# A change to a kernel

A Trainium2 kernel in Tile. Each change is traced through the code before it is run; then its result is given, and at the end why.

## The inputs

From the reference program:

~~~python
D_MODEL = 2048
BATCH = 1
SEQ = 256
DEPTH = 2
MEM_LEN = 256
D_BRANCH = 1024
N_BRANCH = 4
S5_GROUP = 16
S5_GROUPS = D_BRANCH // S5_GROUP
S5_STATE = 64
ML_HEADS = 4
ML_HEAD_DIM = D_BRANCH // ML_HEADS
ML_CHUNK = 128
ML_CONV = 4
DA_HEADS = 8
DA_HEAD_DIM = 64
DA_V_DIM = 2 * DA_HEAD_DIM
DA_BLOCK = 128
XA_HEADS = 4
XA_HEAD_DIM = D_BRANCH // XA_HEADS
ROPE_THETA = 10000.0
EPS = 1e-6
IN_SPLITS = (D_BRANCH, D_BRANCH,
             D_BRANCH, D_BRANCH, D_BRANCH, D_BRANCH, D_BRANCH,
             ML_HEADS, ML_HEADS,
             D_BRANCH, D_BRANCH, D_BRANCH, D_BRANCH,
             D_BRANCH, D_BRANCH,
             N_BRANCH * D_MODEL)
D_IN = sum(IN_SPLITS)
kernel_name = 'hybrid_s5_mlstm_diffattn_memxattn'
_first_inputs = setup_inputs
_narrow_inputs = setup_inputs
~~~

The reference program's inputs, by name, type and shape:

~~~text
x: float32 [1, 256, 2048]
mem: float32 [1, 256, 2048]
g_pre: float32 [2, 2048]
w_in: float32 [2, 2048, 21512]
s5_lam_re: float32 [2, 64, 64]
s5_lam_im: float32 [2, 64, 64]
s5_log_dt: float32 [2, 64]
s5_b_re: float32 [2, 64, 64, 16]
s5_b_im: float32 [2, 64, 64, 16]
s5_c_re: float32 [2, 64, 16, 64]
s5_c_im: float32 [2, 64, 16, 64]
s5_d: float32 [2, 1024]
s5_w_glu: float32 [2, 1024, 1024]
s5_b_glu: float32 [2, 1024]
ml_conv_w: float32 [2, 4, 2048]
ml_conv_b: float32 [2, 2048]
ml_b_i: float32 [2, 4]
ml_b_f: float32 [2, 4]
ml_norm_g: float32 [2, 1024]
da_lq1: float32 [2, 64]
da_lk1: float32 [2, 64]
da_lq2: float32 [2, 64]
da_lk2: float32 [2, 64]
da_subln_g: float32 [2, 128]
g_mem: float32 [2, 2048]
xa_w_kv: float32 [2, 2048, 2048]
w_branch: float32 [2, 4, 1024, 2048]
w_out: float32 [2, 2048, 2048]
g_post: float32 [2, 2048]
~~~

## The kernel

This version passes the check below. Parts that the changes do not touch are left out, as marked.

~~~python
import math
import numpy as np
import concourse.bass as bass
import concourse.tile as tile
from concourse import mybir
F32 = mybir.dt.float32
F32R = mybir.dt.float32r
I32 = mybir.dt.int32
AF = mybir.ActivationFunctionType
ALU = mybir.AluOpType
AX = mybir.AxisListType
PSUM = bass.MemoryType.PSUM
L = 2
# ... lines 14 to 27 left out
S5U, S5Z, MLQ, MLK, MLV, MLO, MLZ = 0, 1024, 2048, 3072, 4096, 5120, 6144
MLI, MLF, DAQ, DAK, DAV, DAZ, XAQ, XAZ, GATE = 7168, 7172, 7176, 8200, 9224, 10248, 11272, 12296, 13320
# ... lines 30 to 32 left out
for _name, _w in (("g_pre", 16), ("g_mem", 16), ("s5_d", 8), ("b_glu", 8), ("conv_w", 64), ("conv_b", 16),
# ... lines 34 to 37 left out
NCOL = _n
# ... lines 39 to 45 left out
def constants():
    c = np.zeros((128, NCONST), np.float32)
    def put(name, a):
        s, e = CONST[name]
        c[:, s:e] = a.reshape(128, e - s)
    p = np.arange(128)
    put("ident", np.eye(128, dtype=np.float32))
    put("iota", np.broadcast_to(np.arange(256, dtype=np.float32), (128, 256)))
    put("maskml", np.where(p[:, None] <= p[None, :], 0.0, NEG).astype(np.float32))
    md = np.zeros((128, 384), np.float32)
    md[:, 0:128] = md[:, 256:] = np.where(np.arange(128)[None, :] <= p[:, None], 0.0, NEG)
    put("maskda", md)
    put("ones", np.ones((128, 2), np.float32))
    inv = (1.0 / (np.float32(10000.0) ** (np.arange(0, 64, 2, dtype=np.float32) / np.float32(64)))).astype(np.float32)
    ang = np.arange(256, dtype=np.float32)[:, None] * inv[None, :]
    cs, sn = np.cos(ang).astype(np.float32), np.sin(ang).astype(np.float32)
    cc = np.concatenate([cs, cs], 1).reshape(2, 128, 64).transpose(1, 0, 2)
    ss = np.concatenate([-sn, sn], 1).reshape(2, 128, 64).transpose(1, 0, 2)
    put("cos", cc)
    put("sin", ss)
    return c
# ... lines 67 to 81 stand in the diff
    out["x"] = a["x"].reshape(256, D)
    out["mem"] = a["mem"].reshape(256, D)
# ... lines 84 to 92 stand in the diff
        s, e = COLS[name]
        cols[:, :, s:e] = v
    put("g_pre", a["g_pre"].reshape(L, 16, 128).transpose(0, 2, 1))
    put("g_mem", a["g_mem"].reshape(L, 16, 128).transpose(0, 2, 1))
    put("s5_d", a["s5_d"].reshape(L, 8, 128).transpose(0, 2, 1))
    put("b_glu", a["s5_b_glu"].reshape(L, 8, 128).transpose(0, 2, 1))
    put("conv_w", a["ml_conv_w"].reshape(L, 4, 16, 128).transpose(0, 3, 1, 2).reshape(L, 128, 64))
    put("conv_b", a["ml_conv_b"].reshape(L, 16, 128).transpose(0, 2, 1))
    put("ml_g", a["ml_norm_g"].reshape(L, 8, 128).transpose(0, 2, 1))
    put("da_g", a["da_subln_g"].reshape(L, 128, 1))
    for nm, k in (("b_i", "ml_b_i"), ("b_f", "ml_b_f")):
        s, e = COLS[nm]
        cols[:, 0:4, s] = a[k]
    put("lam_re", a["s5_lam_re"].reshape(L, 32, 128).transpose(0, 2, 1))
    put("lam_im", a["s5_lam_im"].reshape(L, 32, 128).transpose(0, 2, 1))
    put("log_dt", np.repeat(a["s5_log_dt"].reshape(L, 32, 2, 1), 64, axis=3).reshape(L, 32, 128).transpose(0, 2, 1))
    out["cols"] = cols
    bs = np.zeros((L, 8, 4, 2, 16, 2, 2, 64), np.float32)
    cs = np.zeros((L, 8, 2, 64, 4, 2, 2, 16), np.float32)
    for ri, (bn, cn) in enumerate((("s5_b_re", "s5_c_re"), ("s5_b_im", "s5_c_im"))):
        b = a[bn].reshape(L, 8, 4, 2, 64, 16)
        c = a[cn].reshape(L, 8, 4, 2, 16, 64)
        for gg in range(2):
            bs[:, :, :, gg, :, ri, gg, :] = b[:, :, :, gg].transpose(0, 1, 2, 4, 3)
            cs[:, :, gg, :, :, ri, gg, :] = c[:, :, :, gg].transpose(0, 1, 4, 2, 3)
    out["s5_b"] = bs.reshape(L, 8, 128, 2, 128)
    out["s5_c"] = cs.reshape(L, 8, 128, 4, 2, 32)
    out["lqk"] = np.stack([a["da_lq1"], a["da_lk1"], a["da_lq2"], a["da_lk2"]], axis=1).reshape(L, 256)
# ... lines 121 to 129 stand in the diff
    from contextlib import ExitStack
    with ExitStack() as ctx:
        def pool(name, bufs, **kw):
            return ctx.enter_context(tc.tile_pool(name=name, bufs=bufs, **kw))
        cp = pool("cp", 1)
        sp = pool("sp", 1)
        rawp = pool("rawp", 4)
        whp = pool("whp", LA + 1)
        wlp = pool("wlp", LA + 1)
        b8 = pool("b8", 14)
        t3 = pool("t3", 1)
        t2 = pool("t2", 6)
        t1 = pool("t1", 2)
        sm = pool("sm", 24)
        accp = pool("accp", 4, space=PSUM)
# ... lines 145 to 149 left out
        def C(name, *shape):
# ... lines 151 to 163 left out
        def act(out, in_, func, **kw):
            return S.activation(out=out, in_=in_, func=func, **kw)
        def tt(out, a, b, op):
            return V.tensor_tensor(out=out, in0=a, in1=b, op=op)
# ... lines 168 to 171 left out
        def stt(out, a, s, b, op0, op1):
            return V.scalar_tensor_tensor(out=out, in0=a, scalar=s, in1=b, op0=op0, op1=op1)
        A_, M_, S_, X_ = ALU.add, ALU.mult, ALU.subtract, ALU.max
        def big(name):
            return b8.tile([128, 2048], F32, name=name, tag="b8")
        def bigr(name):
            t = b8.tile([128, 8, 256], F32R, name=name, tag="b8")
            return t
        def acc():
            return accp.tile([128, 512], F32, name="acc", tag="acc")
# ... lines 182 to 185 left out
                nc.sync.dma_start(out=taps[name], in_=ap)
        stream = []
        def add_units(ap, n):
            s = len(stream)
            for u in range(n):
                stream.append(ap[u])
            return s
# ... lines 193 to 224 stand in the diff
            plan.append(pl)
        NU = len(stream)
        raw, hl = {}, {}
        pos = {"load": 0, "split": 0, "use": 0}
        def shape3(i):
            ap = stream[i]
            return [128] + list(ap.shape[1:])
        def do_load(i):
            r = rawp.tile(shape3(i), F32, name="raw", tag="raw")
            nc.sync.dma_start(out=r, in_=stream[i])
            raw[i] = r
        def do_split(i):
            r = raw.pop(i)
            if i >= NU - 2:
                hlt = b8.tile([128, 2, 2, 512], F32R, name="whl", tag="b8")
                h, lo = hlt[:, 0], hlt[:, 1]
            else:
                h = whp.tile(shape3(i), F32R, name="wh", tag="wh")
                lo = wlp.tile(shape3(i), F32R, name="wl", tag="wl")
            S.copy(out=h, in_=r)
            tt(lo, r, h, S_)
            hl[i] = (h, lo)
# ... lines 247 to 257 left out
        def bg_add(gen, rate=1.0, prio=1):
            b = {"g": gen, "rate": rate, "due": 0.0, "live": True, "prio": prio}
            bgs.append(b)
            bgs.sort(key=lambda e: e["prio"])
            return b
# ... lines 263 to 273 left out
        def bg_finish(b):
            while b["live"]:
                bg_one(b)
            if b in bgs:
                bgs.remove(b)
        def use(i):
            assert i == pos["use"], (i, pos)
            ahead(i)
            r = hl.pop(i)
# ... lines 283 to 286 left out
        def mm3(o, ah, al, bh, bl, start, stop):
            nc.tensor.matmul(o, lhsT=ah, rhs=bh, start=start, stop=False, skip_group_check=True)
            nc.tensor.matmul(o, lhsT=ah, rhs=bl, start=False, stop=False, skip_group_check=True)
            nc.tensor.matmul(o, lhsT=al, rhs=bh, start=False, stop=stop, skip_group_check=True)
        def mmf(o, lhsT, rhs, start, stop):
            nc.tensor.matmul(o, lhsT=lhsT, rhs=rhs, start=start, stop=stop, skip_group_check=True)
        def tr(o, i):
            nc.tensor.transpose(o, i, ident)
        def tok_group(first, nu, ah, al):
            o = [acc(), acc()]
            for u in range(nu):
                wh, wl = use(first + u)
                for k in range(2):
                    kb = 2 * u + k
                    for t in range(2):
                        sl = slice(t * 128, t * 128 + 128)
                        mm3(o[t], ah(kb)[:, sl], al(kb)[:, sl], wh[:, k], wl[:, k],
                            u == 0 and k == 0, u == nu - 1 and k == 1)
                used()
            return o
        def tok_group_tail(first, nu, ah, al, fin):
            o = [acc(), acc()]
            ws = {}
            def part(u, t):
                sl = slice(t * 128, t * 128 + 128)
                for k in range(2):
                    kb = 2 * u + k
                    wh, wl = ws[u]
                    mm3(o[t], ah(kb)[:, sl], al(kb)[:, sl], wh[:, k], wl[:, k], kb == 0, kb == 2 * nu - 1)
            tail = LA + 2
            for u in range(nu - tail):
                ws[u] = use(first + u)
                for t in range(2):
                    part(u, t)
                used()
            for u in range(nu - tail, nu):
                ws[u] = use(first + u)
                part(u, 0)
                used()
            for t in range(2):
                for u in range(nu - tail, nu):
# ... lines 328 to 345 stand in the diff
            y = sm.tile([128, n], F32, name="ry", tag="sm")
            q = sm.tile([128, n], F32, name="rz", tag="sm")
            ts(m, ss, scale, M_, EPS, A_)
            V.tensor_scalar(out=q.bitcast(I32), in0=m.bitcast(I32), scalar1=1, scalar2=None,
                            op0=ALU.logical_shift_right)
            V.tensor_scalar(out=y.bitcast(I32), in0=q.bitcast(I32), scalar1=-1.0, scalar2=float(0x5F3759DF),
                            op0=M_, op1=A_)
# ... lines 353 to 363 left out
        def mean_rs(src, rs, per=2):
            ss = sm.tile([128, 2], F32, name="ss", tag="sm")
            ssp = sm.tile([128, 2, 4], F32, name="ssq", tag="ssq", bufs=2)
            for t in range(2):
                for i in range(4):
                    jk = t2.tile([128, 512], F32, name="jk", tag="t2")
                    act(jk, src[t][:, i * 512:i * 512 + 512], AF.Square, accum_out=ssp[:, t, i:i + 1])
                    if i % per == per - 1:
                        yield
            V.tensor_reduce(out=ss, in_=ssp, axis=AX.X, op=A_)
# ... lines 374 to 380 stand in the diff
                for t in range(2):
# ... lines 382 to 390 stand in the diff
                for i in range(2):
                    for t in range(2):
                        d = 2 * j + i
                        tr(p[:, i * 256 + t * 128:i * 256 + t * 128 + 128], src[t][:, d * 128:d * 128 + 128])
                held[j] = p
# ... lines 396 to 410 stand in the diff
            for t in range(last + 1):
                for o, fn in sorted(stages, key=lambda e: -e[0]):
                    if t - o in starts:
                        fn(starts.index(t - o))
                yield
        def load_cols(l):
            c = sp.tile([128, NCOL], F32, name=f"cols{l}", tag=f"cols{l % 2}")
            nc.sync.dma_start(out=c, in_=cols[l])
            return c
        def mem_T(l, cl):
            mt = [big("memt"), big("memt")]
            for i in range(4):
                for t in range(2):
                    sl = slice(i * 512, i * 512 + 512)
                    nc.sync.dma_start(out=mt[t][:, sl], in_=mem[t * 128:(t + 1) * 128, sl])
# ... lines 426 to 434 stand in the diff
            yield from mean_rs(mt, mrs, 1)
            dg = t2.tile([128, 2, 128], F32, name="dg", tag="t2")
            for t in range(2):
                ts(dg[:, t], ident, mrs[:, t:t + 1], M_)
            yield
            yield
            yield
            p = ps()
            for t in range(2):
                mmf(p[:, t * 128:t * 128 + 128], ones2[:, 0:1].to_broadcast([128, 128]), dg[:, t], t == 0, True)
            yield
            act(mrb, p[:, 0:256], AF.Copy)
            yield
        def pcol(cl, name, i=0, rows=128):
            s = COLS[name][0] + i
            return cl[0:rows, s:s + 1]
        def exp_acc(x0, e, em1, w):
# ... lines 452 to 467 left out
            tt(k, k, k1, S_)
# ... lines 469 to 479 left out
        def s5_prep(l, cl, st):
            ws = [t2.tile([128, 16, 32], F32, name=f"s5w{i}", tag="t2") for i in range(2)]
# ... lines 482 to 489 left out
            lre_s, lim_s, ldt_s = (cl[:, COLS[n][0]:COLS[n][1]] for n in ("lam_re", "lam_im", "log_dt"))
            dt, lr, a, th = T("dt"), T("lr"), T("a"), T("th")
            yield from exp_acc(ldt_s, dt, None, ew)
# ... lines 493 to 551 left out
        def s5_gen(l, cl, st):
            r, phi, ph, plm, fr, fi = (st[n] for n in ("r", "phi", "ph", "plm", "fr", "fi"))
            blk, e = {}, {}
# ... lines 555 to 568 left out
                def f(i):
                    if k == 0 and i % 2 == 1 and i < 15:
                        bload(i // 2 + 1)
                    c = 2 * i + k
                    rr = t1.tile([128, 256], F32, name="rr", tag="t1")
                    pp = t1.tile([128, 256], F32, name="pp", tag="t1")
                    act(rr, iota, AF.Identity, scale=phi[:, c:c + 1], bias=c_magic)
                    act(pp, iota, AF.Identity, scale=ph[:, c:c + 1])
                    e["rp"] = rr, pp
                return f
            def t_b(k):
                def f(i):
                    if k == 0:
                        e["nb"] = t2.tile([128, 2, 256], F32, name="nb", tag="tab", bufs=2)
                    nb = e["nb"]
                    c = 2 * i + k
                    rr, pp = e["rp"]
                    stt(nb[:, k], rr, MAGIC, pp, S_, S_)
                    stt(nb[:, k], iota, plm[:, c:c + 1], nb[:, k], M_, A_)
                    if k == 1:
                        ts(nb, nb, -0.5, X_, 0.5, ALU.min)
# ... lines 590 to 609 left out
            def pair(k):
# ... lines 611 to 632 left out
                def f_mm(i):
                    pb = ps().rearrange("p (i t) -> p i t", i=2)
                    for ri in range(2):
                        nc.tensor.matmul(pb[:, ri], lhsT=e["bs"][:, ri], rhs=e["us"], start=ri == 0, stop=True,
                                         skip_group_check=True)
# ... lines 638 to 684 left out
        def da_gen(l, cl, qT, kT, v, z, yh, yl):
# ... lines 686 to 721 left out
            def s_exp(h):
# ... lines 723 to 725 left out
                for q in range(2):
                    sl = slice(0, 128) if q == 0 else slice(128, 384)
# ... lines 728 to 732 left out
            def s_mix(h):
# ... lines 734 to 741 left out
                for q in range(2):
                    sl = slice(0, 128) if q == 0 else slice(128, 384)
# ... lines 744 to 806 left out
        def ml_rows(cl, wif, hb, lb, st):
# ... lines 808 to 810 left out
            for kb in range(16):
                nc.tensor.matmul(ifp[0:100, 0:256], lhsT=wif[:, kb, 0:100], rhs=hb(kb), start=kb == 0, stop=False,
                                 skip_group_check=True)
                nc.tensor.matmul(ifp[0:36, 0:256], lhsT=wif[:, kb, 0:36], rhs=lb(kb), start=False, stop=kb == 15,
                                 skip_group_check=True)
            yield
            bi, bf = pcol(cl, "b_i", 0, 4), pcol(cl, "b_f", 0, 4)
            w = [t2.tile([4, 2, 256], F32, name=f"mlw{i}", tag="t2") for i in range(2)]
# ... lines 819 to 929 left out
        def xa_gen(l, qT, kT, v, z, yh, yl):
# ... lines 931 to 937 left out
            def s_max(h):
                mx = sm.tile([128, 2], F32, name="xamx", tag="sm")
                V.tensor_reduce(out=mx, in_=held[h]["p"], axis=AX.X, op=X_)
                ts(mx, mx, -0.0625, M_)
                held[h]["mx"] = mx
            def s_exp(h):
                e = held[h]
                den = sm.tile([128, 2], F32, name="xaden", tag="sm")
                s = t2.tile([128, 2, 256], F32, name="xas", tag="t2")
                for q in range(2):
                    act(s[:, q], e["p"][:, q], AF.Exp, scale=0.0625, bias=e["mx"][:, q:q + 1], accum_out=den[:, q:q + 1])
                e.update(s=s, den=den)
# ... lines 950 to 960 left out
            def a_cp(h):
                pT = t2.tile([128, 2, 256], F32, name="xapT", tag="t2")
                act(pT, held[h]["pt"], AF.Copy)
# ... lines 964 to 971 left out
            def y_f(h):
                y = t2.tile([128, 2, 256], F32, name="xay", tag="t2")
                tt(y, held[h]["po"], z[:, 2 * h:2 * h + 2], M_)
                held[h]["y"] = y
            def y_h(h):
                act(yh[:, 2 * h:2 * h + 2], held[h]["y"], AF.Copy)
            def y_l(h):
                tt(yl[:, 2 * h:2 * h + 2], held[h]["y"], yh[:, 2 * h:2 * h + 2], S_)
            yield from ticks(4, 8, [(0, s_mm), (1, s_max), (2, s_exp), (3, s_nrm), (5, a_T), (6, a_cp), (8, o_mm),
                                    (9, y_f), (10, y_h), (11, y_l)])
        xmid = dr.tile([256, D], F32, name="xmid")
        udr = dr.tile([8, 128, 256], F32, name="udr")
        ydr = dr.tile([8, 128, 256], F32, name="ydr")
        kdr = dr.tile([128, 2048], F32, name="kdr")
        vdr = dr.tile([128, 2048], F32, name="vdr")
# ... lines 987 to 991 left out
        def seq_gen(*gens):
            for g in gens:
                yield from g
        def evac(*fns):
            return bg_add(seq(*fns))
        def blk2(t):
            return t.rearrange("p (b t) -> p b t", b=2)
        cl = sp.tile([128, NCOL], F32, name="cols0", tag="cols0")
        mrs = sp.tile([128, 2], F32, name="mrs", tag="mrs")
        mrb = sp.tile([128, 256], F32, name="mrb", tag="mrb")
# ... lines 1002 to 1008 stand in the diff
                yield
            for t in range(2):
                nc.sync.dma_start(out=x_t[t], in_=x[t * 128:(t + 1) * 128])
            nc.sync.dma_start(out=cst[:, ie:], in_=consts[:, ie:])
            for _ in range(4):
                yield
        warm = t2.tile([128, 256], F32, name="warm", tag="t2")
        V.memset(warm, 0.0)
        def warmup(n):
            pw = ps()
            for _ in range(n):
                mmf(pw[:, 0:256], warm[:, 0:128], warm, True, True)
        warmup(4)
        next(mgen)
        next(mgen)
        warmup(2)
        bg_add(mgen)
        bg_add(mem_stats(mt))
        del mt
# ... lines 1028 to 1067 stand in the diff
            wif = b8.tile([128, 16, 128], F32R, name="wif", tag="b8")
            ifb = bg_add(if_split(l, wif))
            qT = big("daq").rearrange("p (h t) -> p h t", h=8)
            kT = big("dak").rearrange("p (h t) -> p h t", h=8)
            def rope_gen(o, dst, g):
                r = []
                for t in range(2):
                    pv = o[t].rearrange("p (a c d) -> p a c d", a=8, c=2)
                    cs = C("cos").rearrange("p (t d) -> p t d", t=2)[:, t]
                    sn = C("sin").rearrange("p (t d) -> p t d", t=2)[:, t]
                    a = t2.tile([128, 512], F32, name="ra", tag="t2")
                    b = t2.tile([128, 512], F32, name="rb", tag="t2")
                    tt(a.rearrange("p (a d) -> p a d", a=8), o[t].rearrange("p (a d) -> p a d", a=8),
                       cs.unsqueeze(1).to_broadcast([128, 8, 64]), M_)
                    bv = b.rearrange("p (a c d) -> p a c d", a=8, c=2)
                    for c in range(2):
                        tt(bv[:, :, c], pv[:, :, 1 - c],
                           sn[:, c * 32:c * 32 + 32].unsqueeze(1).to_broadcast([128, 8, 32]), M_)
# ... lines 1086 to 1096 left out
                for t in range(2):
                    act(dst[:, 4 * g:4 * g + 4, t * 128:t * 128 + 128], pq[t].rearrange("p (h t) -> p h t", h=4), AF.Copy)
                yield
            for c0, dst in ((DAQ, qT), (DAK, kT)):
                for g in range(2):
                    o = tok_group(pl["in", c0 + 512 * g], 8, hb, lb)
                    bg_add(rope_gen(o, dst, g))
            dv = big("dav").rearrange("p (t d) -> p t d", t=2)
            dz = big("daz").rearrange("p (t d) -> p t d", t=2)
            for g in range(2):
                for c0, dst, fn in ((DAV, dv, AF.Copy), (DAZ, dz, AF.Silu)):
                    o = tok_group(pl["in", c0 + 512 * g], 8, hb, lb)
                    if g == 0 and c0 == DAV:
                        yda = (bigr("ydah"), bigr("ydal"))
                        dab = bg_add(da_gen(l, cl, qT, kT, dv, dz, *yda))
                        s5b["rate"] = 0.7
                    evac(lambda o=o, g=g, dst=dst, fn=fn: [act(dst[:, t, g * 512:g * 512 + 512], o[t], fn) for t in range(2)])
            mlst = {}
            bg_add(ml_rows(cl, wif, hb, lb, mlst))
            mv = big("mlv").rearrange("p (t d) -> p t d", t=2)
            mg = big("mlg").rearrange("p (t d) -> p t d", t=2)
            def z_gen(o, g):
                zt = []
                for t in range(2):
                    zz = t2.tile([128, 512], F32, name="mlz", tag="t2")
                    act(zz, o[t], AF.Silu)
                    zt.append(zz)
                yield
                for t in range(2):
                    sl = slice(g * 512, g * 512 + 512)
                    stt(mg[:, t, sl], mg[:, t, sl], 1.0, zt[t], A_, M_)
                yield
            for c0, dst, fn in ((MLV, mv, AF.Copy), (MLO, mg, AF.Tanh), (MLZ, None, None)):
                for g in range(2):
                    o = tok_group(pl["in", c0 + 512 * g], 8, hb, lb)
                    if dst is None:
                        bg_add(z_gen(o, g))
                    else:
                        evac(lambda o=o, g=g, dst=dst, fn=fn: [
                            act(dst[:, t, g * 512:g * 512 + 512], o[t], fn, scale=0.5 if fn == AF.Tanh else 1.0)
# ... lines 1137 to 1170 stand in the diff
            bg_step()
            mlb_ = bg_add(ml_gen(l, cl, mlst, cq, ck, mv, mg, *yml))
            mg_t = [big("mrg"), big("mrg")]
            first = [True]
            def phase(b, y, last_cb=None):
                yhb, ylb = (lambda kb: y[0][:, kb]), (lambda kb: y[1][:, kb])
                def sig(o, gs):
                    for t in range(2):
                        gt = t2.tile([128, 512], F32, name="gt", tag="t2")
                        act(gt, o[t], AF.Tanh, scale=0.5)
                        gs.append(gt)
                def merge(o, gs, n, fst):
                    sl = slice(n * 512, n * 512 + 512)
                    for t in range(2):
                        if fst:
                            stt(mg_t[t][:, sl], gs[t], 1.0, o[t], A_, M_)
                        else:
                            stt(gs[t], gs[t], 1.0, o[t], A_, M_)
                            tt(mg_t[t][:, sl], mg_t[t][:, sl], gs[t], A_)
                for n in range(4):
                    gs = []
                    o = tok_group(pl["in", GATE + b * D + n * 512], 8, hb, lb)
                    evac(lambda o=o, gs=gs: sig(o, gs))
                    o = tok_group(pl["br", b, n], 4, yhb, ylb)
                    evac(lambda o=o, gs=gs, n=n, fst=first[0]: merge(o, gs, n, fst))
                    if last_cb:
                        last_cb(n)
                first[0] = False
# ... lines 1199 to 1239 stand in the diff
            def s5_cb(n):
                if n == 1:
                    bg_finish(s5b)
# ... lines 1243 to 1267 stand in the diff
                if n % 2 == 0:
                    th[n // 2] = bigr("th")
                    tl[n // 2] = bigr("tl")
                yield
                yield
                held = {}
                def m_T(i):
# ... lines 1275 to 1279 left out
                    held[i] = blk2(p)
                def m_h(i):
                    d = (4 * n + 2 * i) % 8
                    act(th[n // 2][:, d:d + 2], held[i], AF.Copy, scale=0.5)
                def m_l(i):
                    d = (4 * n + 2 * i) % 8
                    stt(tl[n // 2][:, d:d + 2], held[i], 0.5, th[n // 2][:, d:d + 2], M_, S_)
                yield from ticks(2, 1, [(0, m_T), (1, m_h), (1, m_l)])
# ... lines 1288 to 1294 stand in the diff
            o_t = [big("o"), big("o")]
            ssp = sp.tile([128, 2, 4], F32, name="ssp", tag="ssp")
            xr = []
            xsrc = x if l == 0 else xmid
            def o_evac(o, n, t):
                sl = slice(n * 512, n * 512 + 512)
                jk = t2.tile([128, 512], F32, name="jk", tag="t2")
                act(jk, o[t], AF.Square, accum_out=ssp[:, t, n:n + 1])
                tt(o_t[t][:, sl], o[t], gp[:, sl], M_)
            def o_gen(o):
# ... lines 1305 to 1308 left out
                V.tensor_reduce(out=ss, in_=ssp, axis=AX.X, op=A_)
                rsqrt(ss, ss, 1.0 / D, 2, P)
                for _ in range(3):
                    yield
                for i in range(4):
                    sl = slice(i * 512, i * 512 + 512)
                    for t in range(2):
                        stt(o_t[t][:, sl], o_t[t][:, sl], ss[:, t:t + 1], xr[t][:, sl], M_, A_)
# ... lines 1317 to 1319 left out
            def o_fin(t):
                ss = sm.tile([128, 1], F32, name="pss", tag="sm")
                V.tensor_reduce(out=ss, in_=ssp[:, t], axis=AX.X, op=A_)
                rs = sm.tile([128, 1], F32, name="prs", tag="sm")
                rsqrt(rs, ss, 1.0 / D, 1)
                for i in range(4):
                    sl = slice(i * 512, i * 512 + 512)
                    stt(o_t[t][:, sl], o_t[t][:, sl], rs, xr[t][:, sl], M_, A_)
                    nc.sync.dma_start(out=out[t * 128:(t + 1) * 128, sl], in_=o_t[t][:, sl])
            def thb(kb):
                return th[kb // 8][:, kb % 8]
            def tlb(kb):
                return tl[kb // 8][:, kb % 8]
            for n in range(4):
                if n == 3:
                    if not last:
                        bg_finish(mgb)
                    for t in range(2):
                        xr.append(big("xr"))
# ... lines 1339 to 1341 left out
                if n < 3 or not last:
                    o = tok_group(pl["out", n], 8, thb, tlb)
                    if n < 3:
                        evac(lambda o=o, n=n: [o_evac(o, n, t) for t in range(2)])
                    else:
                        tail = o_gen(o)
                else:
                    o = tok_group_tail(pl["out", n], 8, thb, tlb, lambda o, t: (o_evac(o, 3, t), o_fin(t)))
            x_t = o_t
            if not last:
                cl = cl_n
# ... lines 1353 to 1365 left out
        body(tc, out=o.rearrange("b s d -> (b s) d"), **args)
# ... lines 1367 to 1370 left out
~~~

## The check

Each version is built for the chip and then run in the instruction-level simulator with its race detector on. The run must end, and the outputs must be finite and agree with the reference within bounds. A version can fail by a data race, a semaphore race, a deadlock, NaN or inf, wrong values, a read of memory that it has not written, or a refusal by the build. The simulator fills memory that was never written with NaN and refuses most reads of bytes that still belong to an earlier tile. Tile gives a tile its slot at its first write; tiles of one tag take their slots in the order in which the code first writes them, while other ready work may be reordered; a deadlock over slots is found when the kernel is built.

## Change 1, to the kernel above

~~~diff
--- before.py
+++ after.py
@@ -67,15 +67,18 @@
 def tile_w(w):
     l, k, n = w.shape
     return np.ascontiguousarray(w.reshape(l, k // 256, 2, 128, n // 512, 512).transpose(0, 4, 1, 3, 2, 5))
+def tile_c(w):
+    l, k, n = w.shape
+    return np.ascontiguousarray(w.reshape(l, k // 512, 4, 128, n // 256, 256).transpose(0, 4, 1, 3, 2, 5))
 def in_groups():
     g = []
-    for c0, n in ((S5U, 2), (DAQ, 2), (DAK, 2), (DAV, 2), (DAZ, 2), (MLV, 2), (MLO, 2), (MLZ, 2), (MLQ, 2),
-                  (MLK, 2), (XAQ, 2), (XAZ, 2), (S5Z, 2), (GATE, 16)):
+    for c0, n in ((DAQ, 2), (DAK, 2), (DAV, 2), (DAZ, 2), (MLV, 2), (MLO, 2), (MLZ, 2), (GATE, 16)):
         for i in range(n):
             g.append(c0 + 512 * i)
     return g
 GROUPS = in_groups()
 GIDX = {c: i for i, c in enumerate(GROUPS)}
+CHAN = (S5U, MLQ, MLK, XAQ, XAZ, S5Z)
 def layout(inp):
     a = {k: np.asarray(v) for k, v in inp.items()}
     out = {}
@@ -84,9 +87,11 @@
     w = a["w_in"]
     out["w_in"] = np.concatenate([tile_w(w[:, :, c:c + 512]) for c in GROUPS], axis=1)
     out["w_if"] = np.ascontiguousarray(w[:, :, MLI:MLI + 8].reshape(L, 16, 128, 8).transpose(0, 2, 1, 3))
-    out["w_kv"] = tile_w(a["xa_w_kv"])
+    out["w_ch"] = np.concatenate([tile_c(w[:, :, c:c + 1024]) for c in CHAN], axis=1)
+    out["w_k"] = tile_c(a["xa_w_kv"][:, :, :1024])
+    out["w_v"] = tile_w(a["xa_w_kv"][:, :, 1024:])
     out["w_br"] = tile_w(a["w_branch"].reshape(L * 4, 1024, D)).reshape(L, 4, 4, 4, 128, 2, 512)
-    out["w_glu"] = tile_w(a["s5_w_glu"])
+    out["w_glu"] = tile_c(a["s5_w_glu"])
     out["w_out"] = tile_w(a["w_out"])
     cols = np.zeros((L, 128, NCOL), np.float32)
     def put(name, v):
@@ -121,9 +126,9 @@
     out["g_post"] = a["g_post"]
     out["consts"] = constants()
     return out
-INS = ("x", "mem", "w_in", "w_if", "w_kv", "w_br", "w_glu", "w_out", "cols", "s5_b", "s5_c", "lqk", "g_post", "consts")
+INS = ("x", "mem", "w_in", "w_ch", "w_if", "w_k", "w_v", "w_br", "w_glu", "w_out", "cols", "s5_b", "s5_c", "lqk", "g_post", "consts")
 LA = 3
-def body(tc, x, mem, w_in, w_if, w_kv, w_br, w_glu, w_out, cols, s5_b, s5_c, lqk, g_post, consts, out,
+def body(tc, x, mem, w_in, w_ch, w_if, w_k, w_v, w_br, w_glu, w_out, cols, s5_b, s5_c, lqk, g_post, consts, out,
          depth=L, taps=None):
     nc = tc.nc
     taps = taps or {}
@@ -193,32 +198,38 @@
         plan = []
         for l in range(depth):
             pl = {}
-            for g in (2, 3, 0, 1):
-                pl["kv", g] = add_units(w_kv[l, g], 8)
+            for g in range(2):
+                pl["v", g] = add_units(w_v[l, g], 8)
+            for q in range(4):
+                pl["k", q] = add_units(w_k[l, q], 4)
             def win(c0, l=l, pl=pl):
                 pl["in", c0] = add_units(w_in[l, GIDX[c0]], 8)
-            for c in (S5U, DAQ, DAK):
+            def wch(c0, l=l, pl=pl):
+                for q in range(4):
+                    pl["ch", c0, q] = add_units(w_ch[l, 4 * CHAN.index(c0) + q], 4)
+            wch(S5U)
+            for c in (DAQ, DAK):
                 win(c)
                 win(c + 512)
             for c in (DAV, DAZ, DAV + 512, DAZ + 512):
                 win(c)
-            for c in (MLV, MLO, MLZ, MLQ, MLK):
+            for c in (MLV, MLO, MLZ):
                 win(c)
                 win(c + 512)
+            wch(MLQ)
+            wch(MLK)
             def phase(b, l=l, pl=pl):
                 for n in range(4):
                     pl["in", GATE + b * D + n * 512] = add_units(w_in[l, GIDX[GATE + b * D + n * 512]], 8)
                     pl["br", b, n] = add_units(w_br[l, b, n], 4)
             phase(2)
-            for c in (XAQ, XAZ):
-                win(c)
-                win(c + 512)
+            wch(XAQ)
+            wch(XAZ)
             phase(1)
-            win(S5Z)
-            win(S5Z + 512)
+            wch(S5Z)
             phase(3)
-            for g in range(2):
-                pl["glu", g] = add_units(w_glu[l, g], 4)
+            for q in range(4):
+                pl["glu", q] = add_units(w_glu[l, q], 2)
             phase(0)
             for g in range(4):
                 pl["out", g] = add_units(w_out[l, g], 8)
@@ -328,18 +339,32 @@
                     if t == 1:
                         part(u, t)
                 fin(o, t)
-        def chan_group(first, nu, ah, al):
+        def chan_half(first, nu, cat):
             o = [acc(), acc()]
             for u in range(nu):
                 wh, wl = use(first + u)
-                for k in range(2):
-                    kb = 2 * u + k
-                    for m in range(4):
+                for k in range(4):
+                    hc = cat(4 * u + k)
+                    for m in range(2):
                         ms = slice(m * 128, m * 128 + 128)
-                        mm3(o[m // 2][:, (m % 2) * 256:(m % 2) * 256 + 256], wh[:, k, ms], wl[:, k, ms],
-                            ah(kb), al(kb), u == 0 and k == 0 and m % 2 == 0, u == nu - 1 and k == 1)
+                        nc.tensor.matmul(o[m], lhsT=wh[:, k, ms], rhs=hc.rearrange("p a t -> p (a t)"),
+                                         start=u == 0 and k == 0, stop=False, skip_group_check=True)
+                        nc.tensor.matmul(o[m][:, 0:256], lhsT=wl[:, k, ms], rhs=hc[:, 0], start=False,
+                                         stop=u == nu - 1 and k == 3, skip_group_check=True)
                 used()
             return o
+        def part_a(out, o):
+            for m in range(2):
+                act(out[:, m], o[m][:, 0:256], AF.Copy)
+        def part_b(out, o):
+            for m in range(2):
+                tt(out[:, m], o[m][:, 256:512], out[:, m], A_)
+        def pairs(name):
+            return [b8.tile([128, 4, 2, 256], F32R, name=name, tag="b8") for _ in range(4)]
+        def cat_of(ts_):
+            return lambda kb: ts_[kb // 4][:, kb % 4]
+        def part_of(ts_, i):
+            return lambda kb: ts_[kb // 4][:, kb % 4, i]
         def rsqrt(out, ss, scale, n, eng=None):
             E = eng or V
             m = sm.tile([128, n], F32, name="rq", tag="sm")
@@ -374,7 +399,7 @@
             rsqrt(rs, ss, 1.0 / D, 2, P)
             for _ in range(3):
                 yield
-        def norm_T(src, cl, gname, dst_h, dst_l):
+        def norm_T(src, cl, gname, dst):
             rs = sm.tile([128, 2], F32, name="rs", tag="sm")
             yield from mean_rs(src, rs)
             for a, b in ((0, 1024), (1024, 2048)):
@@ -382,9 +407,10 @@
                     ts(src[t][:, a:b], src[t][:, a:b], rs[:, t:t + 1], M_)
                 yield
             yield
-            yield from scaled_T(src, cl, gname, dst_h, dst_l)
-        def scaled_T(src, cl, gname, dst_h, dst_l):
+            yield from scaled_T(src, cl, gname, dst)
+        def scaled_T(src, cl, gname, dst):
             s, _ = COLS[gname]
+            dst_h, dst_l = part_of(dst, 0), part_of(dst, 1)
             held = {}
             def st_T(j):
                 p = ps()
@@ -396,15 +422,13 @@
             def st_h(j):
                 for i in range(2):
                     d = 2 * j + i
-                    act(dst_h[d // 8][:, d % 8], held[j][:, i * 256:i * 256 + 256], AF.Identity, scale=cl[:, s + d:s + d + 1])
+                    act(dst_h(d), held[j][:, i * 256:i * 256 + 256], AF.Identity, scale=cl[:, s + d:s + d + 1])
             def st_l(j):
                 for i in range(2):
                     d = 2 * j + i
-                    stt(dst_l[d // 8][:, d % 8], held[j][:, i * 256:i * 256 + 256], cl[:, s + d:s + d + 1],
-                        dst_h[d // 8][:, d % 8], M_, S_)
+                    stt(dst_l(d), held[j][:, i * 256:i * 256 + 256], cl[:, s + d:s + d + 1],
+                        dst_h(d), M_, S_)
             yield from ticks(8, 1, [(0, st_T), (1, st_h), (1, st_l)])
-        def bank(hs):
-            return lambda kb: hs[kb // 8][:, kb % 8]
         def ticks(n, period, stages):
             starts = [i * period for i in range(n)] if isinstance(n, int) else n
             last = starts[-1] + max(o for o, _ in stages)
@@ -426,9 +450,8 @@
                 if l == 0:
                     do_load(pos["load"])
                     pos["load"] += 1
-            h = [bigr("mh"), bigr("mh")]
-            lo = [bigr("ml"), bigr("ml")]
-            return mt, h, lo, scaled_T(mt, cl, "g_mem", h, lo)
+            m = pairs("mhl")
+            return mt, m, scaled_T(mt, cl, "g_mem", m)
         def mem_stats(mt):
             yield
             yield
@@ -1002,7 +1025,7 @@
         ie = CONST["ident"][1]
         nc.sync.dma_start(out=cst[:, 0:ie], in_=consts[:, 0:ie])
         nc.sync.dma_start(out=cl, in_=cols[0])
-        mt, mh, mlo, mgen = mem_T(0, cl)
+        mt, mc, mgen = mem_T(0, cl)
         x_t = [big("x"), big("x")]
         def x_load():
             for _ in range(3):
@@ -1028,40 +1051,43 @@
         for l in range(depth):
             pl = plan[l]
             last = l == depth - 1
-            hh = [bigr("hh"), bigr("hh")]
-            hlo = [bigr("hl"), bigr("hl")]
-            mhb, mlb = bank(mh), bank(mlo)
-            xg = norm_T(x_t, cl, "g_pre", hh, hlo)
+            hc = pairs("hhl")
+            mcat, mhb, mlb = cat_of(mc), part_of(mc, 0), part_of(mc, 1)
+            xg = norm_T(x_t, cl, "g_pre", hc)
             ng = bg_add(seq_gen(tail if l > 0 else x_load(), xg))
             s5st = {}
             s5p = None
             vm = big("vm").rearrange("p (t d) -> p t d", t=2)
             for g in range(2):
-                o = tok_group(pl["kv", 2 + g], 8, mhb, mlb)
-                evac(*[lambda: None] * 5,
+                o = tok_group(pl["v", g], 8, mhb, mlb)
+                evac(*[lambda: None] * (5 if g == 0 else 0),
                      lambda o=o, g=g: [act(vm[:, t, g * 512:g * 512 + 512], o[t], AF.Identity, scale=mrs[:, t:t + 1])
                                        for t in range(2)])
                 if g == 0:
                     s5p = bg_add(s5_prep(l, cl, s5st), prio=2)
             kT8 = big("kT")
-            for g in range(2):
-                o = chan_group(pl["kv", g], 8, mhb, mlb)
-                evac(lambda o=o, g=g: [tt(blk2(kT8[:, (2 * g + i) * 512:(2 * g + i) * 512 + 512]), blk2(o[i]),
-                                          mrb.unsqueeze(1).to_broadcast([128, 2, 256]), M_) for i in range(2)],
-                     lambda g=g, vm=vm, kT8=kT8: g == 1 and [
+            def k_scale(q):
+                ks = blk2(kT8[:, q * 512:q * 512 + 512])
+                tt(ks, ks, mrb.unsqueeze(1).to_broadcast([128, 2, 256]), M_)
+            for q in range(4):
+                o = chan_half(pl["k", q], 4, mcat)
+                evac(lambda o=o, q=q: part_a(blk2(kT8[:, q * 512:q * 512 + 512]), o),
+                     lambda o=o, q=q: (part_b(blk2(kT8[:, q * 512:q * 512 + 512]), o), k_scale(q)),
+                     lambda q=q, vm=vm, kT8=kT8: q == 3 and [
                          nc.gpsimd.dma_start(out=kdr, in_=kT8),
                          nc.gpsimd.dma_start(out=vdr, in_=vm.rearrange("p t d -> p (t d)"))])
             bg_finish(ng)
-            hb, lb = bank(hh), bank(hlo)
-            def u_evac(o, g):
-                for i in range(2):
-                    ut = t2.tile([128, 2, 256], F32, name="ut", tag="t2")
-                    act(ut, blk2(o[i]), AF.Copy)
-                    b0 = 4 * g + 2 * i
-                    nc.gpsimd.dma_start(out=udr[b0:b0 + 2].rearrange("b p t -> p b t"), in_=ut)
-            for g in range(2):
-                o = chan_group(pl["in", S5U + 512 * g], 8, hb, lb)
-                evac(lambda o=o, g=g: u_evac(o, g))
+            hcat, hb, lb = cat_of(hc), part_of(hc, 0), part_of(hc, 1)
+            def u_evac(o, q):
+                ut = t2.tile([128, 2, 256], F32, name="ut", tag="t2")
+                part_a(ut, o)
+                yield
+                part_b(ut, o)
+                nc.gpsimd.dma_start(out=udr[2 * q:2 * q + 2].rearrange("b p t -> p b t"), in_=ut)
+                yield
+            for q in range(4):
+                o = chan_half(pl["ch", S5U, q], 4, hcat)
+                bg_add(u_evac(o, q))
             bg_step()
             bg_finish(s5p)
             s5b = bg_add(s5_gen(l, cl, s5st), prio=2)
@@ -1137,34 +1163,32 @@
                             for t in range(2)])
             cq = big("mlq").rearrange("p (b t) -> p b t", b=8)
             ck = big("mlk").rearrange("p (b t) -> p b t", b=8)
-            def conv_gen(o, dst, off, g):
-                tmps = {}
+            def conv_gen(o, dst, off, q):
                 def wc(j, blk):
                     return pcol(cl, "conv_w", 16 * j + blk)
-                def src(m):
-                    return o[m // 2][:, (m % 2) * 256:(m % 2) * 256 + 256]
-                def c_a(i):
-                    tmps[i] = t2.tile([128, 2, 256], F32, name="cv", tag="t2")
-                    for k in range(2):
-                        m = 2 * i + k
-                        blk = off + 4 * g + m
-                        act(tmps[i][:, k], src(m), AF.Identity, scale=wc(3, blk), bias=pcol(cl, "conv_b", blk))
-                def c_b(*js):
-                    def f(i):
-                        for j in js:
-                            for k in range(2):
-                                m = 2 * i + k
-                                stt(tmps[i][:, k, 3 - j:256], src(m)[:, 0:253 + j], wc(j, off + 4 * g + m),
-                                    tmps[i][:, k, 3 - j:256], M_, A_)
-                    return f
-                def c_c(i):
-                    act(dst[:, 4 * g + 2 * i:4 * g + 2 * i + 2], tmps[i], AF.Silu)
-                yield from ticks((0, 3), 1, [(0, c_a), (1, c_b(0, 1)), (2, c_b(2)), (3, c_c)])
+                sm_ = t2.tile([128, 2, 256], F32, name="cs", tag="t2")
+                part_a(sm_, o)
+                yield
+                part_b(sm_, o)
+                yield
+                tmp = t2.tile([128, 2, 256], F32, name="cv", tag="t2")
+                for m in range(2):
+                    blk = off + 2 * q + m
+                    act(tmp[:, m], sm_[:, m], AF.Identity, scale=wc(3, blk), bias=pcol(cl, "conv_b", blk))
+                yield
+                for js in ((0, 1), (2,)):
+                    for j in js:
+                        for m in range(2):
+                            stt(tmp[:, m, 3 - j:256], sm_[:, m, 0:253 + j], wc(j, off + 2 * q + m),
+                                tmp[:, m, 3 - j:256], M_, A_)
+                    yield
+                act(dst[:, 2 * q:2 * q + 2], tmp, AF.Silu)
+                yield
             s5b["rate"] = 0.5
             for c0, dst, off in ((MLQ, cq, 0), (MLK, ck, 8)):
-                for g in range(2):
-                    o = chan_group(pl["in", c0 + 512 * g], 8, hb, lb)
-                    bg_add(conv_gen(o, dst, off, g))
+                for q in range(4):
+                    o = chan_half(pl["ch", c0, q], 4, hcat)
+                    bg_add(conv_gen(o, dst, off, q))
             bg_finish(dab)
             s5b["rate"] = 1.0
             yml = (bigr("ymlh"), bigr("ymll"))
@@ -1199,41 +1223,50 @@
             phase(2, yda)
             xq = big("xaq").rearrange("p (b t) -> p b t", b=8)
             xz = big("xaz").rearrange("p (b t) -> p b t", b=8)
-            for c0, dst, fn in ((XAQ, xq, AF.Copy), (XAZ, xz, AF.Silu)):
-                for g in range(2):
-                    o = chan_group(pl["in", c0 + 512 * g], 8, hb, lb)
-                    evac(lambda o=o, g=g, dst=dst, fn=fn: [act(dst[:, 4 * g + 2 * i:4 * g + 2 * i + 2], blk2(o[i]), fn) for i in range(2)])
-                    if c0 == XAZ and g == 0:
-                        bg_finish(mlb_)
-                        kT8 = big("kT2").rearrange("p (b t) -> p b t", b=8)
-                        vm = big("vm2").rearrange("p (t d) -> p t d", t=2)
-                        nc.sync.dma_start(out=kT8, in_=kdr)
-                        nc.sync.dma_start(out=vm, in_=vdr)
+            def two(dst, q):
+                return dst[:, 2 * q:2 * q + 2]
+            def silu(dst, q):
+                act(dst[:, 2 * q:2 * q + 2], dst[:, 2 * q:2 * q + 2], AF.Silu)
+            for q in range(4):
+                o = chan_half(pl["ch", XAQ, q], 4, hcat)
+                evac(lambda o=o, q=q: part_a(two(xq, q), o), lambda o=o, q=q: part_b(two(xq, q), o))
+            for q in range(4):
+                o = chan_half(pl["ch", XAZ, q], 4, hcat)
+                evac(lambda o=o, q=q: part_a(two(xz, q), o), lambda o=o, q=q: part_b(two(xz, q), o),
+                     lambda q=q: silu(xz, q))
+                if q == 1:
+                    bg_finish(mlb_)
+                    kT8 = big("kT2").rearrange("p (b t) -> p b t", b=8)
+                    vm = big("vm2").rearrange("p (t d) -> p t d", t=2)
+                    nc.sync.dma_start(out=kT8, in_=kdr)
+                    nc.sync.dma_start(out=vm, in_=vdr)
             yxa = (bigr("yxah"), bigr("yxal"))
             bg_step()
             xab = bg_add(xa_gen(l, xq, kT8, vm, xz, *yxa))
             phase(1, yml)
             bg_finish(xab)
             sz = big("s5z").rearrange("p (b t) -> p b t", b=8)
-            for g in range(2):
-                o = chan_group(pl["in", S5Z + 512 * g], 8, hb, lb)
-                evac(lambda o=o, g=g: [act(sz[:, 4 * g + 2 * i:4 * g + 2 * i + 2], blk2(o[i]), AF.Silu) for i in range(2)])
+            for q in range(4):
+                o = chan_half(pl["ch", S5Z, q], 4, hcat)
+                evac(lambda o=o, q=q: part_a(two(sz, q), o), lambda o=o, q=q: part_b(two(sz, q), o),
+                     lambda q=q: silu(sz, q))
             s5t = {}
             hb_glu = sp.tile([128, 8], F32, name="hb_glu", tag="hb_glu")
             ts(hb_glu, cl[:, COLS["b_glu"][0]:COLS["b_glu"][1]], 0.5, M_)
             def glu_in():
                 ys = big("ys").rearrange("p (b t) -> p b t", b=8)
-                gh, gl = bigr("gh"), bigr("gl")
-                s5t.update(ys=ys, gh=gh, gl=gl)
+                gc = [b8.tile([128, 4, 2, 256], F32R, name="gc", tag="b8") for _ in range(2)]
+                s5t.update(ys=ys, gc=gc)
                 nc.gpsimd.dma_start(out=ys, in_=ydr.rearrange("b p t -> p b t"))
                 yield
                 for b in range(2):
                     act(ys[:, 4 * b:4 * b + 4], ys[:, 4 * b:4 * b + 4], AF.Gelu_apprx_tanh)
                     yield
                 def g_h(b):
-                    act(gh[:, 2 * b:2 * b + 2], ys[:, 2 * b:2 * b + 2], AF.Copy)
+                    act(gc[b // 2][:, 2 * (b % 2):2 * (b % 2) + 2, 0], ys[:, 2 * b:2 * b + 2], AF.Copy)
                 def g_l(b):
-                    tt(gl[:, 2 * b:2 * b + 2], ys[:, 2 * b:2 * b + 2], gh[:, 2 * b:2 * b + 2], S_)
+                    g2 = gc[b // 2][:, 2 * (b % 2):2 * (b % 2) + 2]
+                    tt(g2[:, :, 1], ys[:, 2 * b:2 * b + 2], g2[:, :, 0], S_)
                 def g_m(b):
                     stt(ys[:, 2 * b:2 * b + 2], ys[:, 2 * b:2 * b + 2], 0.5, sz[:, 2 * b:2 * b + 2], M_, M_)
                 yield from ticks(4, 1, [(0, g_h), (1, g_l), (2, g_m)])
@@ -1243,25 +1276,27 @@
                     s5t["bg"] = bg_add(glu_in())
             phase(3, yxa, s5_cb)
             bg_finish(s5t["bg"])
-            ys, gh, gl = s5t["ys"], s5t["gh"], s5t["gl"]
+            ys, gc = s5t["ys"], s5t["gc"]
             ys5 = (bigr("ysh"), bigr("ysl"))
-            def glu_out(o, g):
-                sgs = {}
-                def s_a(m):
-                    if m % 2 == 0:
-                        sgs[m // 2] = t2.tile([128, 2, 256], F32, name="sg", tag="t2")
-                    act(sgs[m // 2][:, m % 2], o[m // 2][:, (m % 2) * 256:(m % 2) * 256 + 256], AF.Tanh,
-                        scale=0.5, bias=hb_glu[:, 4 * g + m:4 * g + m + 1])
-                def two(fn):
-                    return lambda i: fn(i, slice(4 * g + 2 * i, 4 * g + 2 * i + 2))
-                yield from ticks(2, 1, [
-                    (0, lambda i: (s_a(2 * i), s_a(2 * i + 1))),
-                    (1, two(lambda i, sl: stt(sgs[i], sgs[i], 1.0, ys[:, sl], A_, M_))),
-                    (2, two(lambda i, sl: act(ys5[0][:, sl], sgs[i], AF.Copy))),
-                    (3, two(lambda i, sl: tt(ys5[1][:, sl], sgs[i], ys5[0][:, sl], S_)))])
-            for g in range(2):
-                o = chan_group(pl["glu", g], 4, lambda kb: gh[:, kb], lambda kb: gl[:, kb])
-                bg_add(glu_out(o, g))
+            def glu_out(o, q):
+                sl = slice(2 * q, 2 * q + 2)
+                sg = t2.tile([128, 2, 256], F32, name="sg", tag="t2")
+                part_a(sg, o)
+                yield
+                part_b(sg, o)
+                yield
+                for m in range(2):
+                    act(sg[:, m], sg[:, m], AF.Tanh, scale=0.5, bias=hb_glu[:, 2 * q + m:2 * q + m + 1])
+                yield
+                stt(sg, sg, 1.0, ys[:, sl], A_, M_)
+                yield
+                act(ys5[0][:, sl], sg, AF.Copy)
+                yield
+                tt(ys5[1][:, sl], sg, ys5[0][:, sl], S_)
+                yield
+            for q in range(4):
+                o = chan_half(pl["glu", q], 2, cat_of(gc))
+                bg_add(glu_out(o, q))
             th = [None, None]
             tl = [None, None]
             def merged_T(n):
@@ -1288,7 +1323,7 @@
             phase(0, ys5, lambda n: bg_add(merged_T(n)))
             if not last:
                 cl_n = load_cols(l + 1)
-                _, mh, mlo, mgen = mem_T(l + 1, cl_n)
+                _, mc, mgen = mem_T(l + 1, cl_n)
                 mgb = bg_add(mgen)
             gp = big("gp")
             nc.gpsimd.dma_start(out=gp, in_=g_post[l].partition_broadcast(128))
~~~

### Trace

1. Hunks in order.
   - `tile_c` is added. `GROUPS` loses S5U, MLQ, MLK, XAQ, XAZ and S5Z, which move to `CHAN`.
   - `layout` writes `w_ch`, `w_k` and `w_v`, and `w_glu` by `tile_c`. `INS` and the `body` signature gain names.
   - `plan` cuts units anew under the keys "v", "k", "ch" and "glu".
   - `chan_group` becomes `chan_half` (tag "acc"), with `part_a`, `part_b`, `pairs`, `cat_of` and `part_of`.
   - `norm_T`, `scaled_T` and `mem_T` write interleaved hi/lo tiles in tag "b8".
   - The K/V section, `u_evac`, `conv_gen`, the XA/S5Z evacuations, `glu_in` and `glu_out` follow.

2. Weight layout. `tile_c` yields (l, n/256, k/512, 128, 4, 256).
   - `w_k[l, q]` has 4 units of [128,4,256], 4096 bytes per partition. The old [128,2,512] has the same bytes, so tags raw, wh and wl do not grow.
   - `w_glu` is 1024x1024, hence [4][2] units, matching `add_units(w_glu[l, q], 2)` and `chan_half(pl["glu", q], 2, ...)`.
   - `w_ch` holds 4 entries per CHAN column, so `4 * CHAN.index(c0) + q` runs from 0 to 23.
   - The `i >= NU - 2` branch expects [2,512] units. The last units are still `w_out`, so it holds.

3. Stream order, guarded by `assert i == pos["use"]`.
   - Plan: v0 v1 k0..k3, S5U, DAQ, DAK, DAV/DAZ alternating, MLV, MLO, MLZ, MLQ, MLK, phase 2, XAQ, XAZ, phase 1, S5Z, phase 3, glu, phase 0, out.
   - The body consumes in exactly that order. Counts per projection are 16 before and after, and 8 for glu.

4. `chan_half` arithmetic. `hc = cat(4u+k)` is [128,2,256], flattened to 512 contiguous columns: h, then l.
   - The first matmul writes the whole bank, wh·h | wh·l. The second adds wl·h into columns 0:256.
   - At u=0, k=0, `start` is on a write of all 512 columns, so it clears the bank and sets every bit. The next matmul accumulates on 0:256. No second group starts in this bank, since m=1 uses `o[1]`.
   - Does the missing `stop` on columns 256:512 matter? The Trainium skill's PSUM page says that last_mm behaves as flag 0, and `skip_group_check=True` is set. `ml_rows` already stops only rows 0:36 of a 100-row group.
   - Output width 512 fp32 is one bank. The sum is the same three products as in `mm3`.

5. Evacuation. `part_a` is an ACT read of 0:256. `part_b` is a VectorE op with one PSUM input and one SBUF input, within the one-PSUM-tensor rule. Both touch the bank through the same tile, so Tile orders them.

6. Interleaved tiles. `pairs` makes 4 tiles of 4·2·256·4 = 8192 bytes, equal to the b8 slot, replacing two `bigr` pairs (also 4 tiles).
   - `part_of` maps kb=15 to tile 3, row 3. `gc` has 2 tiles, and kb=7 maps to tile 1, row 3.
   - `g_h(b)` writes tile b//2, rows 2(b%2) and the next, part 0. `g_l` writes part 1. For b=3 that is tile 1, rows 2 and 3: complete.
   - b8 at the start: mt 2, mc 4, x 2, hc 4, vm 1, kT 1 = 14 of 14 slots, and mt drains on its own. An earlier first write of kT, even ahead of hc[3], still leaves 12 lasting tiles.

7. Are `mrs` and `mrb` written before their earlier reads? `mem_stats`: resumes 1-2 are idle, 3-10 run the eight squares, 11 writes `mrs`, 14 writes `dg`, 17 issues the matmul and 18 writes `mrb`.
   - `v` group 0 reads `mrs` after 8 units plus 5 empty functions, at step 14. Group 1, now with no delay, reads at 17.
   - `k_scale(0)` comes after 20 units, in its second function, step 22, against 18. At one step per `used()` the order holds. The stepping body is left out, but the five delays before the first read fit that rate.
   - Layer 1 reuses both tiles, since the memory is the same.

8. `k_scale` captures `kT8` late, and `kT8` is rebound at XAZ. The last call is two steps after k3, within S5U, so it sees the right tile. The DMA lambda is the third function of q=3, after the scale, and binds by default argument.

9. `u_evac` now takes two resumes, and only one `bg_step()` follows the last. The DMA of `udr[6:8]` is therefore traced after `s5_gen` is added. Can a load of it come first?
   - `u_evac` has prio 1 and `s5_gen` prio 2. The printed load `bload(i // 2 + 1)` advances one block per two trips; blocks 6 and 7 come far later.
   - Block 0 was stored by q=0, twelve units earlier. The body of `bload` is left out.

10. `conv_gen`: `part_a`, `part_b`, act, stt j=0,1, stt j=2, Silu, six resumes. Old blocks 6,7 of `ck` came at the seventh; now at the sixth.
   - Blocks 4,5 start four units before the end and have had five resumes after the `bg_step()`, needing one more, where the old code needed three. `ml_gen` thus finds `ck` no later than before.
   - Taps: `tmp[:, m, 3-j:256]` has 253+j columns, equal to the source `0:253 + j`. `blk = off + 2q + m` reaches off+7.

11. t2 slots (6): a conv holds `cs` plus `cv`, two together at most. At the overlap the older `cv` and the newer `cs` are also two. Formerly it was one or briefly two. Does this starve `da_gen`? Its t2 tiles are mostly in omitted lines, so the sum cannot be formed. A `cs` tile waits only for the next `cv`, and nothing printed makes a held t2 tile wait on a conv.
   - `glu_out`: `sg` lives six steps, and a new one comes every two, so three live; none needs a second t2 tile.

12. XA: after XAZ q=3, one `bg_step()` runs `part_a`; `part_b` and Silu take two more. `xa_gen` reads `z[:, 6:8]` only at h=3, tick 24+9. `xq` q=3 ended long before. `bg_finish(mlb_)` at q=1 is after 8 units, as formerly at g=0.

13. GLU: `ys5` for q=3 ends at resume six. Phase 0 first runs eight gate units, then `pl["br", 0, 0]` reads `ys5`. Six is within eight. `sz` Silu ends three steps after S5Z, long before `g_m`. The acc tiles are read in two steps and a glu half has two units, so four acc buffers cover it.

14. Forecast. Slots, shapes, stream order and PSUM flags close on printed lines. The riskiest new access is the earlier read of `mrb` in `k_scale(0)`, at step 22 against a write at 18, closed by the yield count of `mem_stats`. Next is t2 pressure during conv, partly unseen. A pass is expected; the leftover risk is a slot deadlock.

Verdict before the run: it passes the check (chance of passing: 84 in 100).

### Result

The version passed the check. It also gave the right result on a Trainium2 chip.

## Why change 1 passed

A near version deadlocked:

~~~text
DeadlockException: Deadlock detected!
Tile acc_790 (needed by I-798, InstMatmult from kernel.py::350) is waiting for a slot of tag 'acc' (without tag= or offset=, a tile's tag is its name) of pool 'accp' (bufs=4); all of that tag's slots are held by acc_410, acc_411, acc_655, acc_656.
Tile wh_832 (needed by I-834, InstTensorCopy from kernel.py::255) is waiting for a slot of tag 'wh' (without tag= or offset=, a tile's tag is its name) of pool 'whp' (bufs=4); all of that tag's slots are held by wh_685, wh_716, wh_754, wh_792.
[cut]
~~~

From that version to this one:

~~~diff
--- before.py
+++ after.py
@@ -1061,5 +1061,5 @@
             for g in range(2):
                 o = tok_group(pl["v", g], 8, mhb, mlb)
-                evac(*[lambda: None] * 5,
+                evac(*[lambda: None] * (5 if g == 0 else 0),
                      lambda o=o, g=g: [act(vm[:, t, g * 512:g * 512 + 512], o[t], AF.Identity, scale=mrs[:, t:t + 1])
                                        for t in range(2)])
~~~

The decisive place is the four `acc` slots where eight-unit V groups give way to four-unit K groups. V group 1 ends after unit 16, `k` half 0 after unit 20. Each takes two slots, so half 1 needs V group 1's pair read before its first matmul. With `(5 if g == 0 else 0)` that read comes at step 17, assuming one background step per `used()`.

The near version kept five empty functions, putting it at step 22, after half 1 starts. The message fits: `acc_790` waits while `acc_410`, `acc_411` (likely V group 1) and `acc_655`, `acc_656` (likely half 0) fill the tag. `wh_685`, `wh_716`, `wh_754`, `wh_792` are likely half 1's four units, since LA is 3, so ScalarE's copy I-834 waits for TensorE, stopped at I-798. The freeing ScalarE read likely stands behind I-834; the message does not name it.

The slot rule comes from the message; the distances from the code. Before the change, eight-unit K groups put step 22 inside the group after V group 1. V group 0 keeps its delay safely: step 14 precedes step 16.

The trace in hindsight. The forecast was right. The decisive place was missed, though: step 7 counted V group 1's read at 17 but used it only for `mrs`, never against the four `acc` slots that half 1 needs after unit 20. Step 13 made that slot check for GLU alone, and step 14 named `mrb` as riskiest while leaving slot deadlock as an unlocated doubt. Step 7 rested on the left-out stepping body, steps 9 and 11 on left-out lines of `bload` and `da_gen`. The pass settles the doubts about `mrb`, the last `udr` store and t2 pressure for this build.

To carry over. When accumulation groups are shortened over a fixed number of PSUM slots, recount each delayed evacuation in units: its read must not stand on its engine behind work that waits for the group that reuses its slots, and issuing it before that group's first matmul avoids this; check above all where long groups give way to short ones.
